# A change to a kernel

A Trainium2 kernel in raw Bass. Each change is traced through the code before it is run; then its result is given, and at the end why.

## The inputs

From the reference program:

~~~python
D_MODEL = 1024
BATCH = 1
SEQ = 1024
DEPTH = 2
GRID_W = 64
CTX_LEN = 256
HEAD_DIM = 64
BRANCH_W = D_MODEL // 2
MIX_W = 2 * BRANCH_W
NA_HEADS = BRANCH_W // HEAD_DIM
NA_WIN_ROWS = 8
NA_WIN_COLS = 16
GQA_HEADS = BRANCH_W // HEAD_DIM
GQA_KV_HEADS = 2
GQA_GROUP = GQA_HEADS // GQA_KV_HEADS
GQA_KV_W = GQA_KV_HEADS * HEAD_DIM
ROPE_THETA = 10000.0
ROPE_FREQS = HEAD_DIM // 4
Q_BLOCK = 128
RWKV_HEADS = BRANCH_W // HEAD_DIM
DECAY_LORA = 32
ICLR_LORA = 32
HY_WIDTH = BRANCH_W
HY_ORDER = 2
HY_POS_BANDS = 16
HY_POS_DIM = 1 + 2 * HY_POS_BANDS
HY_FILTER_HIDDEN = 64
HY_DECAY_TARGET = 1e-2
HY_FAST_DECAY_PCT = 0.3
HY_SLOW_DECAY_PCT = 1.5
NORM_EPS = 1e-6
RWKV_GN_EPS = 64e-5
N_ATTN_LAYERS = (DEPTH + 1) // 2
N_REC_LAYERS = DEPTH // 2
ATTN_SPLITS = (BRANCH_W, BRANCH_W, BRANCH_W, BRANCH_W, BRANCH_W, GQA_KV_W, GQA_KV_W, BRANCH_W)
ATTN_IN = 6 * BRANCH_W + 2 * GQA_KV_W
RWKV_SHIFT_W = 3 * BRANCH_W + 2 * DECAY_LORA + 2 * ICLR_LORA
DEPTH_2 = 1
CHUNK = 128
def setup_inputs(seed=0):
    out = dict(first_inputs(seed))
    for name, value in second_inputs(seed + 1).items():
        if name != "x":
            out[name + "_2"] = value
    return out
def setup_inputs(seed=0):
    import zlib
    import numpy as np
    out = dict(_drawn_inputs(seed))
    spreads = {}
    factors = {'gqa_q_gain': 6.051,
     'gqa_k_gain': 5.809,
     'rwkv_w_up': 3.58,
     'rwkv_gn_w': 4.69,
     'rwkv_gn_b': 3.771}
    for name, (base, spread) in spreads.items():
        noise = np.random.default_rng([zlib.crc32(name.encode()), seed]).standard_normal(out[name].shape)
        drawn = base * np.exp(spread * noise) if base else spread * noise
        out[name] = jnp.asarray(drawn.astype(out[name].dtype))
    for name, factor in factors.items():
        out[name] = (out[name] * factor).astype(out[name].dtype)
    return out
~~~

## The kernel

This version passes the check below. Parts that the changes do not touch are left out, as marked.

~~~python
from contextlib import ExitStack
import numpy as np
import concourse.bass as bass
from concourse import mybir
F32 = mybir.dt.float32
F32R = mybir.dt.float32r
ACT = mybir.ActivationFunctionType
ALU = mybir.AluOpType
AX = mybir.AxisListType
P = 128
D = 1024
KT = D // P
LAT = 1024
CTX = 256
TOK = LAT + CTX
LT = LAT // P
CT = CTX // P
HD = 64
HEADS = 8
HW = HEADS * HD
# ... lines 21 to 25 left out
class Linked:
    def __init__(self, eng, sem):
        self.eng, self.sem, self.n = eng, sem, 0
    def __call__(self, ins):
        self.n += 1
        ins.then_inc(self.sem, 1)
        self.eng.wait_ge(self.sem, self.n)
def high(eng, to, src):
    return eng.tensor_copy(to, src)
def low(eng, to, src, hi):
    return eng.tensor_tensor(to, src, hi.bitcast(F32), ALU.subtract)
class Stage:
# ... lines 38 to 41 left out
    def sb(self, name, shape, dt=F32, side="left"):
        return self.stack.enter_context(self.nc.sbuf_tensor(f"{self.name}_{name}", shape, dt, side=side))
    def ps(self, name, shape=(P, 512), dt=F32):
        return self.stack.enter_context(self.nc.psum_tensor(f"{self.name}_{name}", list(shape), dt))
    def sem(self, name):
        s = self.stack.enter_context(self.nc.semaphore(f"{self.name}_{name}"))
        self.sems.append(s)
        return s
# ... lines 50 to 61 left out
    NT = LT + CT
    slots = {1: [0], 2: [1, 2], 3: [3], 4: [4, 5], 5: [6], 6: [7, 8], 7: [9]}
    pad, PADD, REP, table_in, table_out = table
# ... lines 65 to 74 left out
        pt = [st.ps(f"pt{h}") for h in range(2)]
# ... lines 76 to 254 left out
        to = bass.ds(i * 2 * P + p * P, P)
# ... lines 256 to 263 left out
def norm_stage(nc, name, ident, tiles, xT, x_of, y_of=None, gate=None, y_row=None, z_row=None, z_out=None,
               modA=None, modB=None):
# ... lines 266 to 275 left out
        pt = [st.ps(f"pt{i}") for i in range(4)]
        loaded = [st.sem(f"loaded{p}") for p in range(2)]
        row_in = st.sem("row_in")
        z_ready, ss_ready, ms_ready, rt_ready, xn_ready, trans, evac, stored, dve_seq, zz = (st.sem(n) for n in (
            "z_ready", "ss_ready", "ms_ready", "rt_ready", "xn_ready", "trans", "evac", "stored", "dve_seq", "zz"))
        split = st.sem("split")
# ... lines 282 to 293 left out
                def _(sp):
                    sp.dma_start(row[:, :], rowsrc.partition_broadcast(P)).then_inc(row_in, 16)
                    sp.wait_ge(row_in, 16)
# ... lines 297 to 374 left out
def gemm_stage(nc, name, xT, kt, mt, w_of, nb, wn, out_of):
    R = 4 if mt % 4 == 0 else 5
# ... lines 377 to 379 left out
    with Stage(nc, name) as st:
# ... lines 381 to 386 left out
        summed = [st.sem(f"summed{r}") for r in range(R)]
        emptied = [st.sem(f"emptied{r}") for r in range(R)]
        stored = [st.sem(f"stored{r}") for r in range(R)]
        with nc.Block() as block:
# ... lines 391 to 446 left out
            def _(act):
                def split(j, b):
                    act.wait_ge(w_in, (j * 2 + b) * 16 + 16)
                    for g in range(G):
                        ks = slice(g * kg, (g + 1) * kg)
# ... lines 452 to 456 left out
            def _(dve):
                def split(j, b):
                    for g in range(G):
                        ks = slice(g * kg, (g + 1) * kg)
# ... lines 461 to 465 left out
def attn_prep_stage(nc, ap, ident, U, QT, pairs, rope_rows, row0):
    NH = 10
    lo, hi = pairs
    with Stage(nc, f"prep{lo}") as st:
# ... lines 470 to 478 left out
        pt = [st.ps(f"pt{i}") for i in range(8)]
        loaded = [st.sem(f"loaded{p}") for p in range(2)]
        gains_in, ss_ready, ms_ready, rt_ready, roped, trans, evac_a, evac_v, stored, dve_seq = (st.sem(n) for n in (
# ... lines 482 to 484 left out
            def _(sp):
                sp.dma_start(gq[:, 0, :], ap["gqa_q_gain"][0].partition_broadcast(P)).then_inc(gains_in, 16)
                sp.dma_start(gq[:, 1, :], ap["gqa_k_gain"][0].partition_broadcast(P)).then_inc(gains_in, 16)
            @block.vector
            def _(dve):
                link = Linked(dve, dve_seq)
                dve.wait_ge(gains_in, 32)
                link(dve.tensor_scalar(gain[:, 0:8, :], gq[:, 0:1, :].to_broadcast([P, 8, HD]), HD ** -0.5, None, ALU.mult))
                link(dve.tensor_copy(gain[:, 8:10, :], gq[:, 1:2, :].to_broadcast([P, 2, HD])))
        st.clear()
        SRC = [c * P for c in range(8)]
        with nc.Fori(lo, hi) as i:
            with nc.Block() as block:
# ... lines 498 to 538 left out
                def _(dve):
                    link = Linked(dve, dve_seq)
                    for p in range(2):
                        dve.wait_ge(ss_ready, p + 1)
                        link(dve.tensor_reduce(ss[:, p, :], sq[:, :, :], AX.X, ALU.add))
                        dve.tensor_scalar(ss[:, p, :], ss[:, p, :], 1.0 / HD, NORM_EPS, ALU.mult, ALU.add).then_inc(ms_ready, 1)
                        dve.wait_ge(rt_ready, p + 1)
                        link(dve.reciprocal(ss[:, p, :], ss[:, p, :]))
# ... lines 547 to 549 left out
                        for a in range(2):
                            for s in range(2):
                                to, of = 32 * a + 16 * s, 32 * a + 16 * (1 - s)
                                dve.tensor_tensor(tmp[:, :, to:to + 16], xn[p][:, :, of:of + 16],
                                                  cs[p][:, 1:2, to:to + 16].to_broadcast([P, NH, 16]), ALU.mult).then_inc(dve_seq, 1)
                                link.n += 1
                        dve.wait_ge(dve_seq, link.n)
                        link(dve.tensor_tensor(xn[p][:, :, :], xn[p][:, :, :], cs[p][:, 0:1, :].to_broadcast([P, NH, HD]), ALU.mult))
                        dve.tensor_tensor(xn[p][:, :, :], xn[p][:, :, :], tmp[:, :, :], ALU.add).then_inc(roped, 1)
                        dve.wait_ge(roped, p + 1)
                    for p in range(2):
                        dve.wait_ge(trans, 4 + 2 * p + 1)
                        dve.tensor_copy(tb[:, 8:12, p * P:(p + 1) * P], pt[4 * p + 2][:, :].rearrange("p (b t) -> p b t", t=P)).then_inc(evac_v, 1)
# ... lines 563 to 789 stand in the diff
    inv = (np.float32(10000.0) ** (-np.arange(16, dtype=np.float32) / np.float32(16))).astype(np.float32)
    ang = (pos[:, :, None] * inv).astype(np.float32)
    c, s = np.cos(ang), np.sin(ang)
    out = np.zeros((TOK, 2, 2, 2, 16), np.float32)
    out[:, 0] = 1.0
    out[:LAT, 0] = c[:, :, None, :]
    out[:LAT, 1, :, 0], out[:LAT, 1, :, 1] = -s, s
    return out.reshape(TOK, 2, HD)
def window_mask():
    out = np.full((5, P, 640), -1e30, np.float32)
    for k, i in enumerate((0, 1, 3, 6, 7)):
        s = min(max(i - 2, 0), 3)
        for p in range(P):
            qr, qc = 2 * i + p // 64, p % 64
            r0, c0 = min(max(qr - 4, 0), 8), min(max(qc - 8, 0), 48)
            for r in range(10):
                if r0 <= 2 * s + r < r0 + 8:
                    out[k, p, 64 * r + c0:64 * r + c0 + 16] = 0.0
    return out
LAT0, CTX0, PAD_ROWS = 1, LAT + 2, (0, LAT + 1, LAT + CTX + 2)
U2_ROWS = LAT + CTX + 3
# ... lines 811 to 815 left out
def zero_rows_stage(nc, U2):
    with Stage(nc, "zero") as st:
        z = st.sb("z", [1, REC_IN])
        zeroed, stored = st.sem("zeroed"), st.sem("stored")
        with nc.Block() as block:
            @block.vector
            def _(dve):
                dve.memset(z[:, :], 0.0).then_inc(zeroed, 1)
            @block.sync
            def _(sp):
                sp.wait_ge(zeroed, 1)
                for r in PAD_ROWS:
                    sp.dma_start(U2[r:r + 1, :], z[:, :]).then_inc(stored, 16)
                sp.wait_ge(stored, 48)
def rwkv_feature_stage(nc, ap, ident, U2, FE, segments):
    place = [(row0 + i * P, out0 + i * P) for tiles, row0, out0 in segments for i in range(tiles)]
    NT = len(place)
    with Stage(nc, "feat") as st:
# ... lines 834 to 851 left out
        loaded = [st.sem(f"loaded{b}") for b in range(2)]
        def field(n, q):
            return f[n % 2][:, :, :, :].rearrange("p b (f a) d -> p f a b d", f=NF)[:, q]
        def split(v):
            return v.rearrange("p (a b d) -> p a b d", b=2, d=HD)
        with nc.Block() as block:
            @block.sync
            def _(sp):
                def load(n):
# ... lines 861 to 1001 left out
def rwkv_scan_stage(nc, ap, ident, FE, Y):
    NP2 = HEADS // 2
    LEV = 6
    with Stage(nc, "scan") as st:
        tri = st.sb("tri", [P, 4, P])
        masks = st.sb("masks", [P, 16, C])
        one = st.sb("one", [P, 1])
        S = [[st.sb(f"S{d}{c}", [P, NP2, C]) for c in range(2)] for d in range(2)]
# ... lines 1010 to 1022 left out
        X = [st.sb(f"X{d}", [P, LEV, NP2, P]) for d in range(2)]
# ... lines 1024 to 1030 left out
        const_in, cleared, blank = st.sem("const_in"), st.sem("cleared"), st.sem("blank")
# ... lines 1032 to 1456 left out
    for before in (True, False):
# ... lines 1458 to 1471 left out
        const_in, stored = st.sem("const_in"), st.sem("stored")
        loaded = [st.sem(f"loaded{p}") for p in range(2)]
# ... lines 1474 to 1477 left out
            def _(sp):
                for a in range(3):
                    sp.dma_start(taps[:, a, :], ap["hy_short"][0, a].partition_broadcast(P)).then_inc(const_in, 16)
                sp.wait_ge(const_in, 48)
# ... lines 1482 to 1505 left out
                def _(dve):
                    conv(dve, 0)
                @block.gpsimd
                def _(pool):
                    conv(pool, 1)
            st.clear()
def hyena_stage(nc, ap, HX, O):
    with Stage(nc, "hy") as st:
# ... lines 1514 to 1518 left out
        with Stage(nc, "hyp") as sr:
# ... lines 1520 to 1522 left out
            KS = st.sb("KS", [P, 4, 4, HW])
# ... lines 1524 to 1541 left out
        turn = sf.sb("turn", [64, LAT])
# ... lines 1543 to 1714 left out
            def _(act):
                for n in range(4 * len(signals)):
                    act.wait_ge(mm_done, n + 1)
                    if n >= 2:
                        act.wait_ge(taken, n - 1)
                    nc.scalar.copy(od[n % 2][:, :], bank[2 * (n % 4) + 1][:, :]).then_inc(copied, 1)
# ... lines 1721 to 1743 left out
        skip_in, x_in, summed, z_out, y_out, z_mm, copied, taken, y_ready, stored, seq = (st.sem(n) for n in (
            "skip_in", "x_in", "summed", "z_out", "y_out", "z_mm", "copied", "taken", "y_ready", "stored", "seq"))
# ... lines 1746 to 1797 left out
            def _(act):
                for n in range(8):
                    act.wait_ge(z_mm, n + 1)
                    if n >= 2:
                        act.wait_ge(taken, n - 1)
                    nc.scalar.copy(od[n % 2][:, :], bank[2 * (n % 4) + 1][:, :]).then_inc(copied, 1)
# ... lines 1804 to 1843 left out
    window = np.exp(-t[:, None] * np.abs(deltas)).astype(f)[place]
# ... lines 1845 to 1857 left out
def rwkv_readout_stage(nc, ap, FE, Y, O):
    GN_EPS = 64e-5
    with Stage(nc, "read") as st:
# ... lines 1861 to 1865 left out
        const_in, ms_ready, rt_ready, centred, squared, done, stored = (st.sem(n) for n in (
            "const_in", "ms_ready", "rt_ready", "centred", "squared", "done", "stored"))
        loaded = [st.sem(f"loaded{p}") for p in range(2)]
# ... lines 1869 to 1872 left out
            def _(sp):
                sp.dma_start(cst[:, 0, :], ap["rwkv_gn_w"][0].partition_broadcast(P)).then_inc(const_in, 16)
                sp.dma_start(cst[:, 1, :], ap["rwkv_gn_b"][0].partition_broadcast(P)).then_inc(const_in, 16)
                sp.dma_start(cst[:, 2, :], ap["rwkv_r_k"][0].rearrange("h d -> (h d)").partition_broadcast(P)).then_inc(const_in, 16)
                sp.wait_ge(const_in, 48)
        with nc.Fori(0, LT // 2) as i:
            with nc.Block() as block:
# ... lines 1880 to 1893 left out
                def _(act):
                    for p in range(2):
                        act.wait_ge(centred, p + 1)
                        nc.scalar.activation(sq[p][:, :], y[p][:, 0, :], ACT.Square).then_inc(squared, 1)
                        act.wait_ge(ms_ready, p + 1)
                        nc.scalar.activation(m[p][:, 1, :], m[p][:, 1, :], ACT.Sqrt).then_inc(rt_ready, 1)
                def heads(x):
# ... lines 1901 to 1942 left out
        loaded, x_ready, exped, lns, lf, mm_done, seq = (st.sem(n) for n in ("loaded", "x_ready", "exped", "lns", "lf", "mm_done", "seq"))
        with nc.Block() as block:
            @block.sync
            def _(sp):
                sp.dma_start(f[:, :, :], U3[:, 2560:2568].rearrange("(n p) h -> p n h", p=P)).then_inc(loaded, 16)
                sp.dma_start(b[:, :], ap["b_forget_2"][0].partition_broadcast(P)).then_inc(loaded, 16)
                sp.dma_start(tri[:, :], ap["tri128"]).then_inc(loaded, 16)
            @block.scalar
            def _(act):
                act.wait_ge(x_ready, 1)
                nc.scalar.activation(g[:, :, :], g[:, :, :], ACT.Exp).then_inc(exped, 1)
                act.wait_ge(exped, 1)
                nc.scalar.activation(g[:, :, :], g[:, :, :], ACT.Ln, bias=1.0).then_inc(lns, 1)
# ... lines 1956 to 1977 left out
KF = HD + 2
def fox_prep_stage(nc, ident, U3, csum, QF):
    with Stage(nc, "foxp") as st:
# ... lines 1981 to 1983 left out
        pt = [st.ps(f"pt{i}") for i in range(8)]
        loaded = [st.sem(f"loaded{p}") for p in range(2)]
        filled = [st.sem(f"filled{p}") for p in range(2)]
        trans, evac, stored = (st.sem(n) for n in ("trans", "evac", "stored"))
        evac_a = st.sem("evac_a")
        with nc.Fori(0, LT // 2) as i:
            with nc.Block() as block:
# ... lines 1991 to 1999 left out
                def _(dve):
# ... lines 2001 to 2010 left out
                    for p in range(2):
                        for g in (1, 3):
                            dve.wait_ge(trans, 4 * p + g + 1)
                            dve.tensor_copy(tb[:, 4 * g:4 * g + 4, p * P:(p + 1) * P], pt[4 * p + g][0:KF, :].rearrange("p (b t) -> p b t", t=P)).then_inc(evac, 1)
                @block.scalar
                def _(act):
                    for p in range(2):
                        for g in (0, 2):
                            act.wait_ge(trans, 4 * p + g + 1)
                            nc.scalar.copy(tb[:, 4 * g:4 * g + 4, p * P:(p + 1) * P], pt[4 * p + g][0:KF, :].rearrange("p (b t) -> p b t", t=P)).then_inc(evac_a, 1)
                @block.tensor
                def _(pe):
                    for p in range(2):
                        pe.wait_ge(filled[p], 6)
                        for g in range(4):
                            for n in range(4):
                                mm = pe.transpose(pt[4 * p + g][0:KF, n * P:(n + 1) * P], aug[p][:, 4 * g + n, :], ident[:, :])
                            mm.then_inc(trans, 1)
# ... lines 2029 to 2049 stand in the diff
        u = [st.sb(f"u{p}", [P, D]) for p in range(2)]
        t = [st.sb(f"t{p}", [P, HW]) for p in range(2)]
        sq = [st.sb(f"sq{p}", [P, HW]) for p in range(2)]
        m = [st.sb(f"m{p}", [P, 2]) for p in range(2)]
        gb = st.sb("gb", [P, 2, HW])
        ws = st.sb("ws", [P, HEADS, P])
        wsT = st.sb("wsT", [P, HEADS, P])
        tri = st.sb("tri", [P, P])
        bs = st.sb("bs", [HEADS, P])
        bsT = st.sb("bsT", [P, HEADS])
        pt = [st.ps(f"pt{i}") for i in range(3)]
        pm = [st.ps(f"pm{i}") for i in range(2)]
        const_in, trans, gelu, centred, squared, ms_ready, rt_ready, v_ready, mixed, done, stored, seq = (st.sem(n) for n in (
            "const_in", "trans", "gelu", "centred", "squared", "ms_ready", "rt_ready", "v_ready", "mixed", "done", "stored", "seq"))
        loaded = [st.sem(f"loaded{p}") for p in range(2)]
        with nc.Block() as block:
            @block.sync
            def _(sp):
                sp.dma_start(gb[:, 0, :], ap["ln_v_gain_2"][0].partition_broadcast(P)).then_inc(const_in, 16)
                sp.dma_start(gb[:, 1, :], ap["ln_v_bias_2"][0].partition_broadcast(P)).then_inc(const_in, 16)
                sp.dma_start(ws[:, :, :], ap["w_spatial_2"][0].rearrange("g t s -> t g s")).then_inc(const_in, 16)
                sp.dma_start(bs[:, :], ap["b_spatial_2"][0]).then_inc(const_in, 16)
                sp.dma_start(tri[:, :], ap["tri128"]).then_inc(const_in, 16)
            @block.tensor
            def _(pe):
                pe.wait_ge(const_in, 80)
                for g in range(HEADS):
                    pe.transpose(pt[g // 4][:, (g % 4) * P:(g % 4 + 1) * P], ws[:, g, :], ident[:, :])
                pe.transpose(pt[2][:, 0:HEADS], bs[:, :], ident[0:HEADS, 0:HEADS]).then_inc(trans, 1)
            @block.vector
            def _(dve):
                link = Linked(dve, seq)
                dve.wait_ge(trans, 1)
                for g in range(HEADS):
                    link(dve.tensor_tensor(wsT[:, g, :], pt[g // 4][:, (g % 4) * P:(g % 4 + 1) * P], tri[:, :], ALU.mult))
                link(dve.tensor_copy(bsT[:, :], pt[2][:, 0:HEADS]))
# ... lines 2086 to 2108 left out
                def _(pe):
                    for p in range(2):
                        pe.wait_ge(v_ready, p + 1)
                        for g in range(HEADS):
                            mm = pe.matmul(pm[p][:, g * HD:(g + 1) * HD], wsT[:, g, :], u[p][:, HW + g * HD:HW + (g + 1) * HD], start=True, stop=True)
                        mm.then_inc(mixed, 1)
# ... lines 2115 to 2138 left out
def project_stage(nc, name, ident, nt, xT, o_of, w_dram, x_of, mod_of, gates_of=None, o_gain=None, gate_of=None,
                  y_row=None, z_row=None, z_out=None):
    with Stage(nc, name) as st:
# ... lines 2142 to 2152 left out
        pt = [st.ps(f"pt{b}") for b in range(2)]
# ... lines 2154 to 2445 left out
        w_in, high_out, low_out, summed = ([st.sem(f"{n}{u}") for u in range(2)] for n in ("w_in", "high_out", "low_out", "summed"))
# ... lines 2447 to 2518 left out
    ov = out.rearrange("(m p) (h n) -> h m p n", p=P, n=512)
# ... lines 2520 to 2528 left out
        h_high, h_low, w_high, w_low, step_done, summed, emptied_a, emptied_v, stored = (st.sem(n) for n in (
            "h_high", "h_low", "w_high", "w_low", "step_done", "summed", "emptied_a", "emptied_v", "stored"))
# ... lines 2531 to 2609 left out
    ov = out[:, n0:n0 + n].rearrange("r (j b n) -> j b r n", b=2, n=wn)
# ... lines 2611 to 2616 left out
    QT = scratch("QT", (13 * P, TOK))
    PADD = scratch("PADD", (HEADS, PADR, P))
    REP = scratch("REP", (HD, HEADS, PADR, P))
# ... lines 2620 to 2627 left out
    U3 = scratch("U3", (LAT, BLK_IN))
    QF = scratch("QF", (2 * HEADS, KF, LAT))
# ... lines 2630 to 2633 left out
    def pair(dram, first=0):
# ... lines 2635 to 2637 left out
        ident = st.sb("ident", [P, P])
# ... lines 2639 to 2646 left out
                table_in, table_out = s1.sem("table_in"), s1.sem("table_out")
# ... lines 2648 to 2651 left out
                    def _(sp):
                        sp.wait_ge(table_out, 16)
# ... lines 2654 to 2700 left out
    feats, window, dft, idft, alt = hyena_constants()
    s, t = np.meshgrid(np.arange(P), np.arange(P), indexing="ij")
    return dict(ident=np.eye(P, dtype=np.float32), rope=rope_table(), window_mask=window_mask(), tri=tri, scan_masks=scan_masks,
                hy_feats=feats, hy_window=window, dft=dft, idft=idft, alternate=alt,
                tri128=(s <= t).astype(np.float32),
                causal_mask=np.where(s >= t, 0.0, -1e30).astype(np.float32))
# ... lines 2707 to 2718 left out
    data = {name: np.ascontiguousarray(inputs[name]) for name in _INS}
# ... lines 2720 to 2727 left out
~~~

## The check

Each version is built for the chip and then run in the instruction-level simulator with its race detector on. The run must end, and the outputs must be finite and agree with the reference within bounds. A version can fail by a data race, a semaphore race, a deadlock, NaN or inf, wrong values, a read of memory that it has not written, or a refusal by the build. The simulator fills memory that was never written with NaN and refuses most reads of bytes that still belong to an earlier tile. The race detector takes semaphore waits and drains, with what follows from them, as order. Queue order serves between TensorE's matmuls and transposes, except in the row-tile case below; on another engine it does not order a compute instruction's write after an earlier compute instruction's read, whatever the distance. It also counts as data races, when nothing orders them, two engines on one PSUM bank and 32-partition quadrant, reads included; two matmuls from different row tiles of one tiling mode into one bank and quadrant; and two Pool instructions in which different Q7 cores both read or both write the same 16 partitions, the cores being counted from each operand's start partition. A wait on an engine's compute instruction covers its earlier compute instructions. Most reads of SBUF or PSUM bytes last written under another tensor's name are refused, padding included.

## Change 1, to the kernel above

~~~diff
--- before.py
+++ after.py
@@ -563,227 +563,287 @@
                         dve.wait_ge(trans, 4 + 2 * p + 2)
                         dve.tensor_copy(tb[:, 12, p * P:(p + 1) * P], pt[4 * p + 3][:, 0:P]).then_inc(evac_v, 1)
             st.clear()
-def attention_stage(nc, name, ident, loops, K, nk, units, loads, NLOAD, kv_shared, o_out, window=None, causal=None):
+def attention_stage(nc, name, ident, K, nk, units, heads, kv_of, q_in, k_in, v_in, o_out, LA, split, table_in=None, window=None, causal=None):
     SMAX = max(sum(n for _, n in u["keys"]) for u in units)
     NB = (SMAX + 511) // 512
+    NS = LA
+    NPT = 8 - NB * NS - 2
     NQ = max(u["q"] for u in units) + P
     NT = (SMAX + P - 1) // P
+    NU = len(units)
+    kvs = sorted(set(kv_of))
+    lead = [kv_of.index(g) for g in kvs]
     with Stage(nc, name) as st:
-        qT_all = [st.sb(f"qT{s}", [P, NQ]) for s in range(2)]
-        kT_all = [st.sb(f"kT{s}", [P, nk]) for s in range(1 if kv_shared else 2)]
-        qT, kT = [q[0:K, :] for q in qT_all], [k[0:K, :] for k in kT_all]
-        v = [st.sb(f"v{s}", [P, nk // P, HD]) for s in range(1 if kv_shared else 2)]
-        prob = [st.sb(f"prob{s}", [P, SMAX]) for s in range(2)]
-        probT = [st.sb(f"probT{s}", [P, NT, P]) for s in range(2)]
+        q_raw = [st.sb(f"q_raw{i}", [P, NQ]) for i in range(2)]
+        k_raw = [st.sb(f"k_raw{i}", [P, nk]) for i in range(2)]
+        v = [st.sb(f"v{i}", [P, nk // P, HD]) for i in range(2)]
+        if split:
+            q_two = [st.sb(f"q_two{i}", [P, NQ], F32R) for i in range(2)]
+            k_high = [st.sb(f"k_high{i}", [P, nk], F32R) for i in range(2)]
+            k_low = [st.sb(f"k_low{i}", [P, nk], F32R) for i in range(2)]
+        prob = [st.sb(f"prob{i}", [P, SMAX]) for i in range(2)]
+        probT = [st.sb(f"probT{i}", [P, NT, P]) for i in range(2)]
         mx = st.sb("mx", [P, 2])
         den = st.sb("den", [P, 2])
         rden = st.sb("rden", [P, 2])
-        o = st.sb("o", [P, len(units), 2, HD])
-        scores = st.ps("scores", [P, 512 * NB])
-        pt = [st.ps(f"pt{i}") for i in range(3)]
+        o = [st.sb(f"o{i}", [P, NU, 2, HD]) for i in range(2)]
+        scores = [st.ps(f"scores{i}", [P, 512 * NB]) for i in range(NS)]
+        pt = [st.ps(f"pt{i}") for i in range(NPT)]
         po = [st.ps(f"po{i}") for i in range(2)]
-        bufs = dict(qT=qT, kT=kT, v=v)
         if window is not None:
-            table = [st.sb(f"table{s}", [P, 18 * HD]) for s in range(2)]
-            bias = [st.sb(f"bias{s}", [P, 5, 640]) for s in range(2)]
+            table = [st.sb(f"table{i}", [P, 18 * HD]) for i in range(2)]
+            bias = [st.sb(f"bias{i}", [P, 5, 640]) for i in range(2)]
             mask = st.sb("mask", [P, 5, 640])
-            biased = [st.sb(f"biased{s}", [P, SMAX]) for s in range(2)]
-            bufs["table"] = table
+            biased = [st.sb(f"biased{i}", [P, SMAX]) for i in range(2)]
         if causal is not None:
             mask = st.sb("mask", [P, P])
-        const_in = st.sem("const_in")
-        loaded = [st.sem(f"loaded{s}") for s in range(2)]
-        scored, maxed, probs, trans, turned, summed, normed, stored, dve_seq, bias_ready = (st.sem(n) for n in (
-            "scored", "maxed", "probs", "trans", "turned", "summed", "normed", "stored", "dve_seq", "bias_ready"))
-        work = [(s, x) for s in range(2) for x in range(len(units))]
+        const_in, zeroed = st.sem("const_in"), st.sem("zeroed")
+        loaded = [st.sem(f"loaded{i}") for i in range(2)]
+        kv_loaded = [st.sem(f"kv_loaded{i}") for i in range(2)]
+        table_loaded = [st.sem(f"table_loaded{i}") for i in range(2)]
+        stored = [st.sem(f"stored{i}") for i in range(2)]
+        q_high_out, q_low_out, k_high_out, k_low_out = (st.sem(n) for n in ("q_high_out", "q_low_out", "k_high_out", "k_low_out"))
+        scored, maxed, probs, trans, turned, summed, normed, dve_seq, bias_ready = (st.sem(n) for n in (
+            "scored", "maxed", "probs", "trans", "turned", "summed", "normed", "dve_seq", "bias_ready"))
+        work = [(h, x) for h in range(heads) for x in range(NU)]
+        N = len(work)
+        QN = 32 if split else 16
+        KN = 48 if split else 32
         groups = []
-        for s, x in work:
+        for h, x in work:
             tl = units[x]["tiles"]
             groups.append([list(range(g, min(g + 4, len(tl)))) for g in range(0, len(tl), 4)])
         first = [0]
         for g in groups:
             first.append(first[-1] + len(g))
-        zeroed = st.sem("zeroed")
+        def width(w):
+            return sum(n for _, n in units[work[w][1]]["keys"])
+        def has_bias(w):
+            return window is not None and units[work[w][1]]["bias"] is not None
+        def kv(h):
+            return kvs.index(kv_of[h])
+        def scores_done(eng, w):
+            eng.wait_ge(maxed if has_bias(w) else probs, w + 1)
         with nc.Block() as block:
+            @block.sync
+            def _(sp):
+                def load(h):
+                    g = kv(h)
+                    if split:
+                        if h >= 2:
+                            sp.wait_ge(q_high_out, h - 1)
+                            sp.wait_ge(q_low_out, h - 1)
+                    else:
+                        if h >= 2:
+                            sp.wait_ge(scored, (h - 1) * NU)
+                        else:
+                            sp.wait_ge(zeroed, 4)
+                    for r in range(2 if split else 1):
+                        sp.dma_start(q_raw[h % 2][r * HD:r * HD + K, :], q_in(h)).then_inc(loaded[h % 2], 16)
+                    if lead[g] == h:
+                        if g >= 2:
+                            sp.wait_ge(summed, lead[g - 1] * NU)
+                            if split:
+                                sp.wait_ge(k_high_out, g - 1)
+                                sp.wait_ge(k_low_out, g - 1)
+                        for r in range(2 if split else 1):
+                            sp.dma_start(k_raw[g % 2][r * HD:r * HD + K, :], k_in(kv_of[h])).then_inc(kv_loaded[g % 2], 16)
+                        sp.dma_start(v[g % 2][:, :, :], v_in(kv_of[h])).then_inc(kv_loaded[g % 2], 16)
+                    if window is not None:
+                        if h >= 2:
+                            sp.wait_ge(bias_ready, 5 * (h - 1))
+                        for r in range(2):
+                            sp.dma_start(table[h % 2][HD * r:HD * (r + 1), :].rearrange("p (j k) -> p j k", k=HD), table_in(h, r)).then_inc(table_loaded[h % 2], 16)
+                load(0)
+                if window is not None:
+                    sp.dma_start(mask[:, :, :], window.rearrange("c p k -> p c k")).then_inc(const_in, 16)
+                elif causal is not None:
+                    sp.dma_start(mask[:, :], causal).then_inc(const_in, 16)
+                load(1)
+                for h in range(heads):
+                    if h + 2 < heads:
+                        load(h + 2)
+                    if h % 2:
+                        sp.wait_ge(normed, (h + 1) * NU)
+                        sp.dma_start(o_out(h // 2), o[h // 2 % 2][:, :, :, :]).then_inc(stored[h // 2 % 2], 16)
+                for i in range(2):
+                    sp.wait_ge(stored[i], 16 * (heads // 4))
+            def halves(eng, h):
+                g = kv(h)
+                eng.wait_ge(loaded[h % 2], QN * (h // 2 + 1))
+                if h >= 2:
+                    eng.wait_ge(scored, (h - 1) * NU)
+                return g
+            @block.gpsimd
+            def _(pool):
+                for h in range(heads if split else 0):
+                    g = halves(pool, h)
+                    pool.wait_ge(q_high_out, h + 1)
+                    low(pool, q_two[h % 2][HD:P, :], q_raw[h % 2][HD:P, :], q_two[h % 2][HD:P, :]).then_inc(q_low_out, 1)
+                    if lead[g] == h:
+                        pool.wait_ge(k_high_out, g + 1)
+                        if g >= 2:
+                            pool.wait_ge(scored, lead[g - 1] * NU)
+                        low(pool, k_low[g % 2][:, :], k_raw[g % 2][:, :], k_high[g % 2][:, :]).then_inc(k_low_out, 1)
+                    if window is not None:
+                        if h == 0:
+                            pool.wait_ge(const_in, 16)
+                        pool.wait_ge(table_loaded[h % 2], 32 * (h // 2 + 1))
+                        if h >= 2:
+                            pool.wait_ge(maxed, (h - 1) * NU)
+                        for c, off in enumerate((8, 6, 4, 2, 0)):
+                            pool.tensor_tensor(bias[h % 2][:, c, :], table[h % 2][:, off * HD:off * HD + 640], mask[:, c, :], ALU.add).then_inc(bias_ready, 1)
+            @block.tensor
+            def _(pe):
+                def score(w):
+                    h, x = work[w]
+                    u, g, at = units[x], kv(h), 0
+                    if x == 0:
+                        if split:
+                            pe.wait_ge(q_low_out, h + 1)
+                            pe.wait_ge(k_low_out, g + 1)
+                        else:
+                            pe.wait_ge(loaded[h % 2], QN * (h // 2 + 1))
+                        pe.wait_ge(kv_loaded[g % 2], KN * (g // 2 + 1))
+                    if w >= NS:
+                        scores_done(pe, w - NS)
+                    pieces = []
+                    for c0, n in u["keys"]:
+                        while n:
+                            m = min(n, 512 - at % 512)
+                            pieces.append((at, c0, m))
+                            at, c0, n = at + m, c0 + m, n - m
+                    qs = slice(u["q"], u["q"] + P)
+                    for at, c0, m in pieces:
+                        to = scores[w % NS][:, at:at + m]
+                        if split:
+                            pe.matmul(to, q_two[h % 2][:, qs], k_high[g % 2][:, c0:c0 + m], start=True, stop=False)
+                            mm = pe.matmul(to, q_two[h % 2][:, qs], k_low[g % 2][:, c0:c0 + m], start=False, stop=True)
+                        else:
+                            mm = pe.matmul(to, q_raw[h % 2][:, qs], k_raw[g % 2][:, c0:c0 + m], start=True, stop=True)
+                    mm.then_inc(scored, 1)
+                def mix(w):
+                    h, x = work[w]
+                    u, g = units[x], kv(h)
+                    pe.wait_ge(probs, w + 1)
+                    for i, tl in enumerate(groups[w]):
+                        n = first[w] + i
+                        if n >= NPT:
+                            pe.wait_ge(turned, n - NPT + 1)
+                        for a, t in enumerate(tl):
+                            mm = pe.transpose(pt[n % NPT][:, a * P:(a + 1) * P], prob[w % 2][:, t * P:(t + 1) * P], ident[:, :])
+                        mm.then_inc(trans, 1)
+                    if w >= 2:
+                        pe.wait_ge(normed, w - 1)
+                    for i, tl in enumerate(groups[w]):
+                        pe.wait_ge(turned, first[w] + i + 1)
+                        for t in tl:
+                            mm = pe.matmul(po[w % 2][:, 0:HD], probT[w % 2][:, t, :], v[g % 2][:, u["tiles"][t], :],
+                                           start=(t == 0), stop=(t == len(u["tiles"]) - 1))
+                    mm.then_inc(summed, 1)
+                for w in range(N + LA):
+                    if w < N:
+                        score(w)
+                    if w >= LA:
+                        mix(w - LA)
+            @block.scalar
+            def _(act):
+                def halve(h):
+                    g = halves(act, h)
+                    nc.scalar.copy(q_two[h % 2][:, :], q_raw[h % 2][:, :]).then_inc(q_high_out, 1)
+                    if lead[g] == h:
+                        act.wait_ge(kv_loaded[g % 2], KN * (g // 2 + 1))
+                        nc.scalar.copy(k_high[g % 2][:, :], k_raw[g % 2][:, :]).then_inc(k_high_out, 1)
+                def softmax(w):
+                    n = width(w)
+                    act.wait_ge(maxed, w + 1)
+                    if w >= 2:
+                        act.wait_ge(trans, first[w - 1])
+                        act.wait_ge(normed, w - 1)
+                    src = biased[w % 2] if has_bias(w) else scores[w % NS]
+                    nc.scalar.activation(prob[w % 2][:, 0:n], src[:, 0:n], ACT.Exp, bias=mx[:, w % 2:w % 2 + 1],
+                                         accum_out=den[:, w % 2:w % 2 + 1]).then_inc(probs, 1)
+                def turn(w):
+                    if w >= 2:
+                        act.wait_ge(summed, w - 1)
+                    for i, tl in enumerate(groups[w]):
+                        n = first[w] + i
+                        act.wait_ge(trans, n + 1)
+                        nc.scalar.copy(probT[w % 2][:, tl[0]:tl[-1] + 1, :],
+                                       pt[n % NPT][:, 0:len(tl) * P].rearrange("p (b t) -> p b t", t=P)).then_inc(turned, 1)
+                if split:
+                    halve(0)
+                    halve(1)
+                for w in range(N + LA):
+                    if w >= LA:
+                        turn(w - LA)
+                        if split and work[w - LA][1] == 0 and 2 <= work[w - LA][0] + 1 < heads:
+                            halve(work[w - LA][0] + 1)
+                    if 0 <= w - LA + 1 < N:
+                        softmax(w - LA + 1)
             @block.vector
             def _(dve):
-                for t in qT_all + kT_all:
-                    dve.memset(t[:, :], 0.0).then_inc(zeroed, 1)
-                dve.wait_ge(zeroed, len(qT_all + kT_all))
-            if window is not None or causal is not None:
-                @block.sync
-                def _(sp):
-                    if window is not None:
-                        sp.dma_start(mask[:, :, :], window.rearrange("c p k -> p c k")).then_inc(const_in, 16)
-                    else:
-                        sp.dma_start(mask[:, :], causal).then_inc(const_in, 16)
-                    sp.wait_ge(const_in, 16)
-        loop = ExitStack()
-        idx = []
-        for n in loops:
-            idx.append(loop.enter_context(nc.Fori(0, n)))
-        with loop:
-            with nc.Block() as block:
-                @block.sync
-                def _(sp):
-                    loads(sp, idx, bufs, loaded)
-                    sp.wait_ge(normed, len(work))
-                    o_out(sp, idx, o, stored)
-                if window is not None:
-                    @block.gpsimd
-                    def _(pool):
-                        for s in range(2):
-                            pool.wait_ge(loaded[s], NLOAD[s])
-                            for c, off in enumerate((8, 6, 4, 2, 0)):
-                                pool.tensor_tensor(bias[s][:, c, :], table[s][:, off * HD:off * HD + 640], mask[:, c, :], ALU.add).then_inc(bias_ready, 1)
-                @block.tensor
-                def _(pe):
-                    def score(w):
-                        s, x = work[w]
-                        u = units[x]
-                        ks = 0 if kv_shared else s
-                        pe.wait_ge(loaded[s], NLOAD[s])
-                        if kv_shared:
-                            pe.wait_ge(loaded[0], NLOAD[0])
-                        if w:
-                            biased_before = window is not None and units[work[w - 1][1]]["bias"] is not None
-                            pe.wait_ge(maxed if biased_before else probs, w)
-                        at = 0
-                        for c0, n in u["keys"]:
-                            while n:
-                                m = min(n, 512 - at % 512)
-                                mm = pe.matmul(scores[:, at:at + m], qT_all[s][:, u["q"]:u["q"] + P], kT_all[ks][:, c0:c0 + m], start=True, stop=True)
-                                at, c0, n = at + m, c0 + m, n - m
-                        mm.then_inc(scored, 1)
-                    def mix(w):
-                        s, x = work[w]
-                        u = units[x]
-                        ks = 0 if kv_shared else s
-                        pe.wait_ge(probs, w + 1)
-                        if w >= 2:
-                            pe.wait_ge(normed, w - 1)
-                        for g, tl in enumerate(groups[w]):
-                            n = first[w] + g
-                            if n >= 3:
-                                pe.wait_ge(turned, n - 2)
-                            for a, t in enumerate(tl):
-                                mm = pe.transpose(pt[n % 3][:, a * P:(a + 1) * P], prob[w % 2][:, t * P:(t + 1) * P], ident[:, :])
-                            mm.then_inc(trans, 1)
-                        for g, tl in enumerate(groups[w]):
-                            pe.wait_ge(turned, first[w] + g + 1)
-                            for t in tl:
-                                mm = pe.matmul(po[w % 2][:, 0:HD], probT[w % 2][:, t, :], v[ks][:, u["tiles"][t], :],
-                                               start=(t == 0), stop=(t == len(u["tiles"]) - 1))
-                        mm.then_inc(summed, 1)
-                    for w in range(len(work) + 1):
-                        if w < len(work):
-                            score(w)
-                        if w:
-                            mix(w - 1)
-                @block.scalar
-                def _(act):
-                    def softmax(w):
-                        s, x = work[w]
-                        n = sum(m for _, m in units[x]["keys"])
-                        act.wait_ge(maxed, w + 1)
-                        if w >= 2:
-                            act.wait_ge(trans, first[w - 1])
-                            act.wait_ge(normed, w - 1)
-                        src = biased[w % 2] if window is not None and units[x]["bias"] is not None else scores
-                        nc.scalar.activation(prob[w % 2][:, 0:n], src[:, 0:n], ACT.Exp, bias=mx[:, w % 2:w % 2 + 1],
-                                             accum_out=den[:, w % 2:w % 2 + 1]).then_inc(probs, 1)
-                    def turn(w):
-                        if w >= 2:
-                            act.wait_ge(summed, w - 1)
-                        for g, tl in enumerate(groups[w]):
-                            n = first[w] + g
-                            act.wait_ge(trans, n + 1)
-                            nc.scalar.copy(probT[w % 2][:, tl[0]:tl[-1] + 1, :],
-                                           pt[n % 3][:, 0:len(tl) * P].rearrange("p (b t) -> p b t", t=P)).then_inc(turned, 1)
-                    for w in range(len(work) + 1):
-                        if w:
-                            turn(w - 1)
-                        if w < len(work):
-                            softmax(w)
-                @block.vector
-                def _(dve):
-                    link = Linked(dve, dve_seq)
-                    def maximum(w):
-                        s, x = work[w]
-                        u = units[x]
-                        n = sum(m for _, m in u["keys"])
-                        dve.wait_ge(scored, w + 1)
-                        src = scores
-                        if window is not None and u["bias"] is not None:
-                            if w >= 2:
-                                dve.wait_ge(probs, w - 1)
-                            dve.wait_ge(bias_ready, 5 * (s + 1))
-                            src = biased[w % 2]
-                            dve.tensor_tensor(src[:, 0:640], scores[:, 0:640], bias[s][:, u["bias"], :], ALU.add).then_inc(dve_seq, 1)
-                            link.n += 1
-                            link(dve.tensor_copy(src[:, 640:n], scores[:, 640:n]))
-                        if causal is not None:
-                            link(dve.tensor_tensor(scores[:, n - P:n], scores[:, n - P:n], mask[:, :], ALU.add))
-                        if w >= 2:
-                            dve.wait_ge(probs, w - 1)
-                        link(dve.tensor_reduce(mx[:, w % 2:w % 2 + 1], src[:, 0:n], AX.X, ALU.max))
-                        dve.tensor_scalar(mx[:, w % 2:w % 2 + 1], mx[:, w % 2:w % 2 + 1], -1.0, None, ALU.mult).then_inc(maxed, 1)
-                    def normalize(w):
-                        s, x = work[w]
-                        dve.wait_ge(probs, w + 1)
-                        link(dve.reciprocal(rden[:, w % 2:w % 2 + 1], den[:, w % 2:w % 2 + 1]))
-                        dve.wait_ge(summed, w + 1)
-                        dve.tensor_scalar(o[:, x, s, :], po[w % 2][:, 0:HD], rden[:, w % 2:w % 2 + 1], None, ALU.mult).then_inc(normed, 1)
-                    for w in range(len(work) + 1):
-                        if w < len(work):
-                            maximum(w)
-                        if w:
-                            normalize(w - 1)
+                link = Linked(dve, dve_seq)
+                if not split:
+                    for t in q_raw + k_raw:
+                        dve.memset(t[:, :], 0.0).then_inc(zeroed, 1)
+                if causal is not None:
+                    dve.wait_ge(const_in, 16)
+                def maximum(w):
+                    h, x = work[w]
+                    u, n, src = units[x], width(w), scores[w % NS]
+                    dve.wait_ge(scored, w + 1)
+                    if w >= 2:
+                        dve.wait_ge(probs, w - 1)
+                    if has_bias(w):
+                        dve.wait_ge(bias_ready, 5 * (h + 1))
+                        to = biased[w % 2]
+                        dve.tensor_tensor(to[:, CTX:CTX + 640], src[:, CTX:CTX + 640], bias[h % 2][:, u["bias"], :], ALU.add).then_inc(dve_seq, 1)
+                        link.n += 1
+                        link(dve.tensor_copy(to[:, 0:CTX], src[:, 0:CTX]))
+                        src = to
+                    if causal is not None:
+                        link(dve.tensor_tensor(src[:, n - P:n], src[:, n - P:n], mask[:, :], ALU.add))
+                    dve.tensor_reduce(mx[:, w % 2:w % 2 + 1], src[:, 0:n], AX.X, ALU.max, negate=True).then_inc(maxed, 1)
+                def normalize(w):
+                    h, x = work[w]
+                    dve.wait_ge(probs, w + 1)
+                    link(dve.reciprocal(rden[:, w % 2:w % 2 + 1], den[:, w % 2:w % 2 + 1]))
+                    dve.wait_ge(summed, w + 1)
+                    if x == 0 and h % 2 == 0 and h >= 4:
+                        dve.wait_ge(stored[h // 2 % 2], 16 * (h // 4))
+                    dve.tensor_scalar(o[h // 2 % 2][:, x, h % 2, :], po[w % 2][:, 0:HD], rden[:, w % 2:w % 2 + 1], None, ALU.mult).then_inc(normed, 1)
+                for w in range(N + LA):
+                    if w < N:
+                        maximum(w)
+                    if w >= LA:
+                        normalize(w - LA)
             st.clear()
 PADR = 19
 def na_stage(nc, ap, ident, U, QT, REP, O):
     start = [min(max(i - 2, 0), 3) for i in range(LT)]
     kind = [{8: 0, 6: 1, 4: 2, 2: 3, 0: 4}[2 * s - 2 * i + 8] for i, s in enumerate(start)]
-    units = [dict(q=i * P, keys=[(s * P, 640), (LAT, CTX)], tiles=[s + a for a in range(5)] + [8, 9], bias=k)
+    units = [dict(q=i * P, keys=[(LAT, CTX), (s * P, 640)], tiles=[8, 9] + [s + a for a in range(5)], bias=k)
              for i, (s, k) in enumerate(zip(start, kind))]
     units += [dict(q=LAT + i * P, keys=[(LAT, CTX)], tiles=[8, 9], bias=None) for i in range(CT)]
-    qv = QT[0:HW, :].rearrange("(j s d) t -> j s d t", s=2, d=HD)
-    kv = QT[HW:2 * HW, :].rearrange("(j s d) t -> j s d t", s=2, d=HD)
-    vv = U[:, 1024:1536].rearrange("(m p) (j s d) -> j s p m d", p=P, s=2, d=HD)
-    tables = [bass.AP(tensor=REP.tensor, offset=(1 - r) * P + HD - 1,
-                      ap=[[2 * PADR * P, 4], [PADR * P, 2], [HEADS * PADR * P - 1, HD], [P, 18], [1, HD]]) for r in range(2)]
-    def loads(sp, idx, b, loaded):
-        (j,) = idx
-        for s in range(2):
-            sp.dma_start(b["qT"][s][:, :], qv[j, s]).then_inc(loaded[s], 16)
-            sp.dma_start(b["kT"][s][:, :], kv[j, s]).then_inc(loaded[s], 16)
-            sp.dma_start(b["v"][s][:, :, :], vv[j, s]).then_inc(loaded[s], 16)
-            for r in range(2):
-                sp.dma_start(b["table"][s][HD * r:HD * (r + 1), :].rearrange("p (j k) -> p j k", k=HD), tables[r][j, s]).then_inc(loaded[s], 16)
+    qv = QT[0:HW, :].rearrange("(h d) t -> h d t", d=HD)
+    kv = QT[HW:2 * HW, :].rearrange("(h d) t -> h d t", d=HD)
+    vv = U[:, 1024:1536].rearrange("(m p) (h d) -> h p m d", p=P, d=HD)
     ov = O[:, 0:HW].rearrange("(x p) (j s d) -> j p x s d", p=P, s=2, d=HD)
-    def out(sp, idx, o, stored):
-        (j,) = idx
-        sp.dma_start(ov[j], o[:, :, :, :]).then_inc(stored, 16)
-        sp.wait_ge(stored, 16)
-    attention_stage(nc, "na", ident, [4], HD, TOK, units, loads, [80, 80], False, out, window=ap["window_mask"])
+    def table_in(h, r):
+        return bass.AP(tensor=REP.tensor, offset=(1 - r) * P + HD - 1 + h * PADR * P,
+                       ap=[[HEADS * PADR * P - 1, HD], [P, 18], [1, HD]])
+    attention_stage(nc, "na", ident, HD, TOK, units, HEADS, list(range(HEADS)), lambda h: qv[h], lambda g: kv[g], lambda g: vv[g], lambda j: ov[j],
+                    2, True, table_in=table_in, window=ap["window_mask"])
 def gqa_stage(nc, ap, ident, U, QT, O):
     units = [dict(q=i * P, keys=[(0, TOK)], tiles=list(range(10)), bias=None) for i in range(LT)]
     units += [dict(q=LAT + i * P, keys=[(LAT, CTX)], tiles=[8, 9], bias=None) for i in range(CT)]
-    qv = QT[2 * HW:3 * HW, :].rearrange("(g j s d) t -> g j s d t", j=2, s=2, d=HD)
+    qv = QT[2 * HW:3 * HW, :].rearrange("(h d) t -> h d t", d=HD)
     kv = QT[3 * HW:3 * HW + 2 * HD, :].rearrange("(g d) t -> g d t", d=HD)
     vv = U[:, 2688:2816].rearrange("(m p) (g d) -> g p m d", p=P, d=HD)
-    def loads(sp, idx, b, loaded):
-        g, j = idx
-        sp.dma_start(b["kT"][0][:, :], kv[g]).then_inc(loaded[0], 16)
-        sp.dma_start(b["v"][0][:, :, :], vv[g]).then_inc(loaded[0], 16)
-        for s in range(2):
-            sp.dma_start(b["qT"][s][:, :], qv[g, j, s]).then_inc(loaded[s], 16)
-    ov = O[:, HW:2 * HW].rearrange("(x p) (g j s d) -> g j p x s d", p=P, j=2, s=2, d=HD)
-    def out(sp, idx, o, stored):
-        g, j = idx
-        sp.dma_start(ov[g, j], o[:, :, :, :]).then_inc(stored, 16)
-        sp.wait_ge(stored, 16)
-    attention_stage(nc, "gqa", ident, [2, 2], HD, TOK, units, loads, [48, 16], True, out)
+    ov = O[:, HW:2 * HW].rearrange("(x p) (j s d) -> j p x s d", p=P, s=2, d=HD)
+    attention_stage(nc, "gqa", ident, HD, TOK, units, HEADS, [h // 4 for h in range(HEADS)], lambda h: qv[h], lambda g: kv[g], lambda g: vv[g],
+                    lambda j: ov[j], 1, True)
 def rope_table():
     t = np.arange(LAT)
     pos = np.stack([t // 64, t % 64], -1).astype(np.float32)
@@ -2029,21 +2089,10 @@
             st.clear()
 def fox_stage(nc, ap, ident, U3, QF, O):
     units = [dict(q=i * P, keys=[(0, P * (i + 1))], tiles=list(range(i + 1)), bias=None) for i in range(LT)]
-    qv = QF[0:8].rearrange("(j s) c t -> j s c t", s=2)
-    kv = QF[8:16].rearrange("(j s) c t -> j s c t", s=2)
-    vv = U3[:, 2048:2560].rearrange("(m p) (j s d) -> j s p m d", p=P, s=2, d=HD)
-    def loads(sp, idx, b, loaded):
-        (j,) = idx
-        for s in range(2):
-            sp.dma_start(b["qT"][s][:, :], qv[j, s]).then_inc(loaded[s], 16)
-            sp.dma_start(b["kT"][s][:, :], kv[j, s]).then_inc(loaded[s], 16)
-            sp.dma_start(b["v"][s][:, :, :], vv[j, s]).then_inc(loaded[s], 16)
+    vv = U3[:, 2048:2560].rearrange("(m p) (h d) -> h p m d", p=P, d=HD)
     ov = O[:, HW:D].rearrange("(x p) (j s d) -> j p x s d", p=P, s=2, d=HD)
-    def out(sp, idx, o, stored):
-        (j,) = idx
-        sp.dma_start(ov[j], o[:, :, :, :]).then_inc(stored, 16)
-        sp.wait_ge(stored, 16)
-    attention_stage(nc, "fox", ident, [4], KF, LAT, units, loads, [48, 48], False, out, causal=ap["causal_mask"])
+    attention_stage(nc, "fox", ident, KF, LAT, units, HEADS, list(range(HEADS)), lambda h: QF[h], lambda g: QF[HEADS + g], lambda g: vv[g],
+                    lambda j: ov[j], 2, False, causal=ap["causal_mask"])
 def spatial_stage(nc, ap, ident, U3, O):
     LN_EPS = 1e-5
     with Stage(nc, "sgu") as st:
~~~

### Trace

1. The hunks.
- Hunk 1 rewrites `attention_stage`. The `Fori` loop goes and all 8 heads are unrolled in one block.
- New SBUF tiles are `q_raw`, `k_raw`, F32R `q_two`, `k_high`, `k_low`, and two `o` buffers. PSUM holds `scores` ×NS, `pt` ×NPT and `po` ×2.
- New semaphores are `kv_loaded`, `table_loaded`, `stored[2]` and the four high/low counters.
- `na_stage` puts the context keys first (LA=2, split). `gqa_stage` uses LA=1, split.
- Hunk 2 sets `fox_stage` to LA=2, no split, K=66.

2. PSUM. na: SMAX 896, NB 2, NS 2, NPT 2, so 4+2+2=8 banks. gqa: NB 3, NS 1, NPT 3, so 3+3+2=8. fox: SMAX 1024, 4+2+2=8. All fit.

3. SBUF for na, bytes per partition. The ten q/k tiles are 5120 each, 51200. `v` 5120, `prob` 7168, `probT` 7168, `o` 10240, `table` 9216, `bias` 25600, `mask` 12800, `biased` 7168. The total is about 135.7 KB, with 30720 new from the split tiles, 5120 from the second `o`. Tiles held open by the outer stage are in lines left out, so the total cannot be formed.

4. Program orders for LA=2.
- PE: s0, s1, s2, m0, s3, m1, ...
- ACT: halve0, halve1, sm0, then turn0, sm1, turn1, sm2, ...
- DVE: max0, max1, max2, n0, max3, n1, ...

Does `maximum(2)` ahead of `normalize(0)` block? It waits `scored>=3` and `probs>=1`. sm0 needs only `maxed>=1`. s2 needs `scores_done(0)`, which is met by max0 or sm0. m0 needs `probs>=1`, and turn0 follows its transposes. sm2 needs `trans>=first[1]` and `normed>=1`; n0 needs `summed>=1` from m0. max3 needs s3, issued after m0, and `probs>=2` from sm1, which follows turn0. No cycle forms on these trips.

5. Transposes with NPT=2. A unit has at most 7 tiles in na and 8 in fox, so at most 2 groups. `pe.wait_ge(turned, n - NPT + 1)` refers to groups of earlier units, whose turns ACT issues earlier. gqa has 3 groups and NPT=3, so the same reasoning applies.

6. Head boundary in na, NU=10. `halve(2)` comes after `turn(10)` and waits `scored>=10` and `loaded[0]>=64`. SP's `load(2)` waits `q_high_out>=1`, `q_low_out>=1`, `summed>=10`, `k_high_out>=1`, `k_low_out>=1`, `bias_ready>=5`, and each of these comes from work ahead of turn10. s20 needs `q_low_out>=3`, and Pool gets there after `scored` values of 10 or less. SP orders load2, load3, store0, load4. load3 needs `summed>=20`, store0 needs `normed>=20`, and load4 needs `summed>=30`. `halve(3)` sits after turn20 and is needed only at s30. `normalize(40)` waits `stored[0]>=16`, issued long before. The final waits are 32 per slot, from two stores each, and these match.

7. ACT's write of `k_high[g % 2]` for g≥2: is it ordered after PE's reads? In na g=h, and `halves` waits `scored>=(h-1)*NU`, which covers head h-2. Pool's read of `k_high` for g-2 is ordered through `load`'s `k_low_out>=g-1` wait and `kv_loaded`. gqa has only g=0 and g=1, so it has no reuse. That wait chain closes the question.

8. `q_two`. ACT writes all 128 rows; Pool waits `q_high_out>=h+1` and overwrites rows 64..127 with raw minus high. PE waits `q_low_out`, and its `k_low_out` wait implies `k_high_out`. The product (qh+ql)·kh + (qh+ql)·kl gives the full score. Each piece lies in one bank with start then stop back to back: 256, 256, 384 in na. The bias offsets `CTX:CTX + 640` and `tiles=[8, 9] + ...` match the new key order.

9. Pool neighbours. The race detector counts Q7 cores from each operand's start partition, and flags two Pool instructions in which different cores both read or both write the same 16 partitions. The q `low` starts at partition 64, so its core 0 covers partitions 64..79. The k `low` and the bias adds start at partition 0, so core 4 covers them. The operands are different tensors: `q_two`/`q_raw` against `k_*`, `table`, `mask`, `bias`. A later q `low` on the same slot has the same start partition. The five bias adds all read `mask` and `table` from partition 0, with the same cores. No shared bytes are touched by different cores.

10. `mx` with LA=2. max(w) writes `mx[w % 2]` after `probs>=w-1`, which is sm(w-2), its reader. `den[w % 2]` is rewritten after `normed>=w-1`. `rden[w % 2]` is rewritten in n(w) after n(w-2) read it: n(w) waits `probs>=w+1`, and sm(w) waited `normed>=w-1`, so the order holds through that chain. `biased` is covered by the same `probs` wait.

11. `scores` reuse in na. `scores_done` waits `maxed` for biased units. The DVE add and copy precede the reduce that increments `maxed`, so they are covered. Unbiased units wait `probs`. DVE and ACT on one bank are separated by `maxed`. `bias[h % 2]` is rewritten after `maxed>=(h-1)*NU`.

12. fox loads, no split. `load(0)` waits `zeroed>=4`, and so does `load(1)`, so all memsets precede the DMAs into rows 0..65. For h≥2, q waits `scored>=(h-1)*8`. k and v wait `summed>=lead[g-1]*NU`, which implies the scores of g-2. PE waits `loaded` 16 per trip and `kv_loaded` 32 per trip. Zero rows 66..127 reach PE through `zeroed` and the loads.

13. Shared DMA semaphores. The Trainium skill, "DMA: Bandwidth & Descriptors", warns that a partial count on a semaphore shared by in-flight DMAs proves nothing. `loaded[h % 2]` is always waited at a full multiple, and head h+2's DMAs issue only after signals that follow the wait for head h.
- In the split case, Pool's and ACT's waits precede `q_*_out`.
- `kv_loaded` waits by ACT and PE precede `k_high_out` and `summed`.
- `table_loaded` waits precede `bias_ready`.
- `stored[0]`: store2 waits `normed>=6*NU`, which follows DVE's wait at h=4.
Every increment is ordered after the earlier wait.

14. gqa SP. `load(4)` loads kv group 1 into slot 1 with no earlier user. `halve(4)` waits `kv_loaded[1]>=48`, from three DMAs. PE's `k_low_out>=g+1` is 1 for h=0..3 and 2 afterwards. With LA=1, ACT runs sm0, turn0, sm1; s1 waits `probs>=1` before m0, and this proceeds.

15. Legality. The F32R writes come from ACT `copy` and Pool `tensor_tensor`, and Pool touches no PSUM. DMAs write only F32 tiles. `negate=True` on `tensor_reduce` is new; the Trainium skill does not say whether it is accepted, nor whether Pool may write float32r. The table offset `h * PADR * P` equals the old 2j+s strides.

16. Weighing. No traced wait cycle or unordered access was found. The riskiest new access is ACT's rewrite of `q_two` and `k_high` while PE runs two units ahead, closed by `eng.wait_ge(scored, (h - 1) * NU)`. What remains open is the build's handling of `negate` and Pool's float32r output, and the outer SBUF total. The forecast is a pass.

Verdict before the run: it passes the check (chance of passing: 66 in 100).

### Result

The version failed with a data race.

~~~text
RaceCondition: Serialization hazard (Pool instruction with Q7 core 0 reading SBUF partitions 64-79 then Pool instruction with Q7 core 4 reading SBUF partitions 64-79): the earlier instruction is Pool instruction #6 and engine Pool is only synchronized with Pool instructions through #4 when the current instruction issues; two Q7 cores both reading, or both writing, the same 16 SBUF partitions at the same time can corrupt data and hang the Pool engine (seen on trn2 hardware). Make the Pool engine wait for the earlier instruction's completion before it issues the current one.
Earlier instruction:
I-2282 :  PL TensorTensor wait:S[na_q_high_out]>=1 out=[dt.float32r@na_q_two0_set+81920:[[1280, 64], [1, 1280]]] in=[dt.float32@na_q_raw0_set+81920:[[1280, 64], [1, 1280]], dt.float32@na_q_two0_set+81920:[[1280, 64], [1, 1280]]] op=AluOpType.subtract  update:S[na_q_low_out]++1
Current instruction:
I-2284 :  PL TensorTensor wait:S[na_k_high_out]>=1 out=[dt.float32r@na_k_low0_set:[[1280, 128], [1, 1280]]] in=[dt.float32@na_k_raw0_set:[[1280, 128], [1, 1280]], dt.float32@na_k_high0_set:[[1280, 128], [1, 1280]]] op=AluOpType.subtract  update:S[na_k_low_out]++1
~~~

## Trying a fix

The message names the na stage's head 0. Earlier Pool instruction I-2282 is the q `low`, reading `q_raw0` and `q_two0` from partition 64, so core 0 serves partitions 64-79. Current instruction I-2284 is the k `low`, starting at 0, so core 4 serves them. Pool waits only for `k_high_out`, ACT's work; Pool instruction #6 is not covered. Step 9 counted these cores but excused them because the tensors differ; the rule concerns partitions, not bytes. The change's `q_two[h % 2][HD:P, :]` subtraction set this off. The same slip occurs at q low to bias, at bias to the next head's q low, and, in gqa, at k low to q low and between heads. Pool must wait for its own completion at every switch; waits after each group supply this without moving operands.

~~~diff
--- before.py
+++ after.py
@@ -681,4 +681,5 @@
                     pool.wait_ge(q_high_out, h + 1)
                     low(pool, q_two[h % 2][HD:P, :], q_raw[h % 2][HD:P, :], q_two[h % 2][HD:P, :]).then_inc(q_low_out, 1)
+                    pool.wait_ge(q_low_out, h + 1)
                     if lead[g] == h:
                         pool.wait_ge(k_high_out, g + 1)
@@ -686,4 +687,5 @@
                             pool.wait_ge(scored, lead[g - 1] * NU)
                         low(pool, k_low[g % 2][:, :], k_raw[g % 2][:, :], k_high[g % 2][:, :]).then_inc(k_low_out, 1)
+                        pool.wait_ge(k_low_out, g + 1)
                     if window is not None:
                         if h == 0:
@@ -694,4 +696,5 @@
                         for c, off in enumerate((8, 6, 4, 2, 0)):
                             pool.tensor_tensor(bias[h % 2][:, c, :], table[h % 2][:, off * HD:off * HD + 640], mask[:, c, :], ALU.add).then_inc(bias_ready, 1)
+                        pool.wait_ge(bias_ready, 5 * (h + 1))
             @block.tensor
             def _(pe):
~~~

Every change between a Pool start of 64 and one of 0 now has a completion wait between the two instructions. Counts are one per q head, one per k group and five per bias head, all issued before their waits, so no new wait cycle arises and no space is added. A fault hidden behind this first one, in gqa, fox or the numerical results, remains possible; the other traced reuse chains hold, so a pass is likely. Chance of passing: 85 in 100.

The patched version passed the check.

The pass confirms that completion waits on Pool's own semaphores order each switch between starts 64 and 0; the patched version was not run on a chip. This cures the fault and keeps the change. In na the `k_low_out` wait adds more order than needed: it gives up overlap between the k subtraction and the bias adds, both starting at partition 0. No run tested a wait alone.

"at bias to the next head's q low" is true only from head 0 to head 1. From head 2 on, `pool.wait_ge(q_high_out, h + 1)` already orders it, since `halve(h)` follows a `turn` of the previous head. "and between heads" is false for gqa heads without a k subtraction: both q subtractions start at 64. "Pool must wait for its own completion at every switch" is too strict: a wait on another engine's work that itself follows the earlier Pool instruction orders the switch too, as that `q_high_out` wait does.

## Why change 1 failed

The deciding rule comes from the check's description and the message: two unordered Pool instructions race when different cores both read, or both write, the same 16 partitions. Sharing a tensor is no part of it. Before the change, this stage's Pool adds all started at partition 0, which kept each core on its own partitions.

The message reports corruption and hangs on trn2. The Trainium skill, "GPSIMD Engine Reference", confirms that consecutive Pool instructions are no barrier between cores.

The trace in hindsight. Step 9 went wrong. It stated the rule correctly and found core 0 and core 4 both on partitions 64..79, then added a condition that the rule does not contain: "No shared bytes are touched by different cores."

The printed Pool block showed `[HD:P, :]` followed by `[:, :]` with no wait on `q_low_out` between them, met already at h=0 of na. Head 0's full-height instructions were also open against head 1's q subtraction, because ACT runs `halve(1)` up front.

Step 13's "Pool's and ACT's waits precede `q_*_out`" holds, but these do not order Pool's k subtraction after its q subtraction of the same head. Step 16 then ranked a closed ScalarE access as the riskiest. The `negate` and the float32r output of Pool that it doubted are both in the patched version, so the check accepts both.

To carry over. When a change gives Pool instructions with different start partitions, compare each one with its unordered Pool neighbours by partition range, whatever the tensors, and look for an explicit Pool drain, or a Pool wait on the completion semaphore of the earlier instruction or of a later Pool compute instruction, or on work that is itself ordered after that completion, across loop trips too.
